# A change to a kernel

A Trainium2 kernel in raw Bass. Each change is traced through the code before it is run; then its result is given, and at the end why.

## The inputs

From the reference program:

~~~python
D_MODEL = 1024
BATCH = 1
SEQ = 256
DEPTH = 1
CHUNK = 64
Q_BLOCK = 128
A_HEADS = 8
A_HEAD_DIM = D_MODEL // 16
A_WIDTH = A_HEADS * A_HEAD_DIM
POOL_WINDOWS = (2, 4, 8, 16)
POOL_GROUPS = len(POOL_WINDOWS)
POOL_WIDTH = D_MODEL // 4
POOL_GROUP_DIM = POOL_WIDTH // POOL_GROUPS
CONV_WIDTH = D_MODEL // 4
CONV_K = 3
N_BRANCH = 3
MIX_WIDTH = A_WIDTH + POOL_WIDTH + CONV_WIDTH
D_FF = 4 * D_MODEL
RMS_EPS = 1e-6
NEG_INF = -1e30
IN_COLS = 3 * A_WIDTH + A_HEADS + POOL_WIDTH + 3 * CONV_WIDTH + N_BRANCH * D_MODEL
MIX_WIDTH_2 = D_MODEL
HEAD_DIM = 64
A_WIDTH_2 = D_MODEL // 4
B_WIDTH = D_MODEL // 2
C_WIDTH = D_MODEL // 4
A_HEADS_2 = A_WIDTH_2 // HEAD_DIM
B_HEADS = B_WIDTH // HEAD_DIM
C_GROUPS = C_WIDTH // HEAD_DIM
IN_COLS_2 = 2 * A_WIDTH_2 + 3 * B_WIDTH + 2 * C_WIDTH
CHUNK_2 = 128
MOBA_BLOCK = 256
MOBA_TOPK = 3
Q_BLK = 64
CONV_WIDTH_2 = 31
MEM_LEN = 256
X_HEADS = 4
X_HEAD_DIM = D_MODEL // X_HEADS
D_FF_2 = 4 * D_MODEL
EPS = 1e-6
def setup_inputs(seed=0):
    out = dict(first_inputs(seed))
    for name, value in second_inputs(seed + 1).items():
        if name != "x":
            out[name + "_2"] = value
    return out
def setup_inputs(seed=0):
    import zlib
    import numpy as np
    out = dict(_drawn_inputs(seed))
    spreads = {}
    factors = {'g_mix_post': 2.904,
     'g_ff_pre': 2.889,
     'g_ff_post': 3.222,
     'b_f': 64.0,
     'pool_scale': 2.904,
     'gate_ln_g_2': 14.076,
     'gate_ln_b_2': 35.165,
     'b_s_2': 25.903,
     'b_dw_2': 3.026,
     'conv_gn_b_2': 20.365,
     'conv_gn_g_2': 4.137,
     'post_ffn_g_2': 2.732}
    for name, (base, spread) in spreads.items():
        noise = np.random.default_rng([zlib.crc32(name.encode()), seed]).standard_normal(out[name].shape)
        drawn = base * np.exp(spread * noise) if base else spread * noise
        out[name] = __import__('jax').numpy.asarray(drawn.astype(out[name].dtype))
    for name, factor in factors.items():
        out[name] = (out[name] * factor).astype(out[name].dtype)
    return out
~~~

## The kernel

This version passes the check below. Parts that the changes do not touch are left out, as marked.

~~~python
from contextlib import ExitStack
import numpy as np
import concourse.bass as bass
import concourse.mybir as mybir
from concourse.alu_op_type import AluOpType as ALU
F32 = mybir.dt.float32
F32R = mybir.dt.float32r
ACT = mybir.ActivationFunctionType
AX = mybir.AxisListType
P = 128
D = 1024
S = 256
NT = S // P
KD = D // P
UK = 2
UN = 512
RING = 4
NEG = -1e30
EPS = 1e-6
NH, DH = 8, 64
XD = 256
WINDOWS = (2, 4, 8, 16)
TAPS3, TAPS31 = 3, 31
FF_STEPS = 8
FF_LEAD, FF_NEXT, FF_BANKS = (0,), (2, 6), (0, 2)
CUTS = ((0, P), (P, P + S))
DMA = 16
MIX_B_BANKS, Q2_BANKS = (0, 2), (2, 4)
FL_LO = 32
BLOCK = 32
FOLD_BANK = 7
GATE_M, GATE_F = range(2)
ROWS = (("b_ada", 2), ("g_mix_post", 0), ("b_ada", 5), ("g_ff_post", 0))
SMALL_LOADS = 5
COLUMNS = (("c", 8), ("mem_g_2", 8), ("g_mix_pre", 8), ("b_ada", 48), ("g_ff_pre", 8), ("pre_mix_g_2", 8),
           ("pre_x_g_2", 8), ("pre_ffn_g_2", 8), ("w_dw_2", 62), ("conv_w", 6), ("pool_scale", 2), ("b_dw_2", 2),
           ("conv_gn_g_2", 2), ("conv_gn_b_2", 2), ("gate_ln_g_2", 2), ("gate_ln_b_2", 2))
COL_AT = dict(zip([n for n, _ in COLUMNS], np.cumsum([0] + [k for _, k in COLUMNS]).tolist()))
N_COLS = sum(k for _, k in COLUMNS)
G_MEM, G_MIX, B_ADA, G_FF, G_MIX2, G_X2, G_FF2 = (COL_AT[n] for n in (
    "mem_g_2", "g_mix_pre", "b_ada", "g_ff_pre", "pre_mix_g_2", "pre_x_g_2", "pre_ffn_g_2"))
W_DW, W_CONV, C_POOL, C_BDW, C_GNG, C_GNB, C_LNG, C_LNB = (COL_AT[n] for n in (
    "w_dw_2", "conv_w", "pool_scale", "b_dw_2", "conv_gn_g_2", "conv_gn_b_2", "gate_ln_g_2", "gate_ln_b_2"))
FIRST, MIX_B, GATES = 0, 16, 20
BRANCH, OUT, MEM_KE, FF1 = 44, 52, 60, 62
MEM_K0, GLU2, Q2, K2, MEM_K1, GELU2, V2, MEM_V0 = 126, 130, 134, 138, 142, 144, 148, 152
OUT2, MEM_V1, XQ, XO, FF2 = 156, 164, 168, 176, 184
UNITS = 248
# ... lines 49 to 55 stand in the diff
XO_AHEAD = 4
# ... lines 57 to 63 stand in the diff
    return a % ADA_RING if a < ADA_LATE else (2, 4, 5)[(a - ADA_LATE) % 3]
def ada_loads(a):
    return sum(1 for b in range(a + 1) if ada_slot(b) == ada_slot(a))
def ada_before(a):
    return max((b for b in range(a) if ada_slot(b) == ada_slot(a)), default=None)
def unit_sources(t):
    def unit(w, r0, c0):
        return w[bass.ds(r0, UK * P), bass.ds(c0, UN)].rearrange("(k p) n -> p k n", p=P)
    def tall(w, c0):
        return [w[bass.ds(j * 2 * UK * P, 2 * UK * P), bass.ds(c0, S)].rearrange("(k p) n -> p k n", p=P) for j in range(2)]
    def slab(w, c0):
        return [unit(w, j * UK * P, c0) for j in range(RING)]
    def feed_forward(w1, w2):
        def back(i):
            return [unit(w2, i * UN + (q % 2) * UK * P, (q // 2) * UN) for q in range(RING)]
        units = slab(w1, 0)
        for i in range(FF_STEPS - 1):
            units += slab(w1, (i + 1) * UN) + back(i)
        return units + back(FF_STEPS - 1)
    units = []
    w_in = t["w_in"][0]
    for k in range(KD):
        rows = w_in[bass.ds(k * P, P), :]
        units += [rows[:, c:c + 2 * w].rearrange("p (a n) -> p a n", n=w)[:, :, 0:UN]
                  for c, w in ((0, UN), (2 * UN, UN + NH))]
    for s in range(1, 8):
        units += slab(w_in, 3 * NH * DH + NH + s * UN)
    for w in (t["w_branch"][0], t["w_out"][0]):
        units += slab(w, 0) + slab(w, UN)
    w_in2, w_xkv = t["w_in_2"][0], t["w_xkv_2"][0]
    units += tall(w_xkv, UN)
    units += feed_forward(t["w_ff1"][0], t["w_ff2"][0])
    units += slab(w_xkv, 0)
    for c0 in (2048, 512, 1024):
        units += slab(w_in2, c0)
    units += tall(w_xkv, UN + S) + slab(w_in2, 0) + slab(w_in2, 1536) + slab(w_xkv, 2 * UN)
    units += [unit(t["w_out_2"][0], k * UK * P, n * UN) for n, k in OUT2_ORDER]
    units += slab(w_xkv, 3 * UN)
    units += slab(t["w_xq_2"][0], 0) + slab(t["w_xq_2"][0], UN)
    units += [unit(t["w_xo_2"][0], k * UK * P, n * UN) for n, k in XO_ORDER]
    units += feed_forward(t["w_ff1_2"][0], t["w_ff2_2"][0])
    assert len(units) == UNITS
    return units
def ada_source(t, a):
    if a < ADA_FIRST:
        return t["w_ada_T"][bass.ds((D if a % 2 == 0 else 0) + a // 2 * P, P), :]
    if ADA_COLS <= a < ADA_LATE:
        return t["w_ada_T"][bass.ds(2 * D + (a - ADA_COLS) * P, P), :]
    k, c = (a - ADA_FIRST) % KD, (2 if a < ADA_COLS else 5) * D
    return t["w_ada"][0][bass.ds(k * P, P), c:c + D]
def gate_bank(c):
    return 2 * ((c + 1) % 2) if c else 6
def as_f32(ap):
    return ap.bitcast(F32)
def two(buf, k):
    return buf[:, k:k + 2, :]
def pair(buf, k):
    return buf[:, k:k + 2].rearrange("p a s -> p (a s)")
class Count:
    def __init__(self, sem, base):
        self.sem, self.base = sem, base
    def at(self, n):
        return self.sem, self.base + n
class Shared:
    def __init__(self, new, names):
        self.sems, self.n = {name: new(name) for name in names}, dict.fromkeys(names, 0)
    def stage(self, name, per):
        base = self.n[name]
        self.n[name] += per
        return Count(self.sems[name], base)
class Turn:
    NAMES = ("norm_squares", "norm_rstd", "normed", "turned", "turned_hi", "turned_lo", "norm_made")
    def __init__(self, shared, scaled_first, halves=(1, 1), made=0, by_tile=False):
        self.halves = halves
        self.squares = shared.stage("norm_squares", NT)
        self.rstd = shared.stage("norm_rstd", NT if scaled_first else 1)
        self.normed = shared.stage("normed", sum(halves) if scaled_first else 0)
        self.turned = shared.stage("turned", 0 if by_tile else KD // 2)
        self.hi = shared.stage("turned_hi", 0 if by_tile else KD)
        self.lo = shared.stage("turned_lo", 0 if by_tile else KD)
# ... lines 144 to 168 left out
class Attention:
    NAMES = ("scores", "logits_read", "logit_max", "exp", "exp_recip", "prob", "prob_turned", "probT",
             "attended", "attended_hi", "attended_br")
    def __init__(self, shared):
        (self.scores, self.logits, self.max, self.exp, self.recip, self.prob, self.turned, self.probT, self.out,
         self.br_hi, self.br) = (shared.stage(name, 4) for name in self.NAMES)
class Signals:
    def __init__(self, new):
# ... lines 177 to 207 left out
        self.att1, self.att2, self.cross = Attention(attentions), Attention(attentions), Attention(attentions)
# ... lines 209 to 242 left out
class Memory:
    def __init__(self, nc, ctx):
# ... lines 245 to 343 left out
        self.turned1 = [probT[:, :, 0:384]] * 4
# ... lines 345 to 378 left out
def sp_program(nc, t, out, m, s):
# ... lines 380 to 386 left out
    def load_ada(a):
        slot = ada_slot(a)
        if ada_before(a) is not None:
# ... lines 390 to 413 left out
def act_program(nc, t, m, s):
# ... lines 415 to 426 left out
    def square_sum(turn, tt, src, junk=m.junk):
# ... lines 428 to 433 left out
    def gain_hi(turn, gain, dst, pairs=range(KD // 2), ps=m.chunk_ps, single=None):
        for b in pairs:
            act.wait_ge(*turn.turned.at(b + 1))
# ... lines 437 to 440 left out
    def shifted_hi(turn, gain, shift):
        for k in range(KD):
            if k % 2 == 0:
                act.wait_ge(*turn.turned.at(k // 2 + 1))
# ... lines 445 to 491 left out
    def take_both(a, g, b, turned):
        act.wait_ge(*a.turned.at(g + 1))
        act.copy(turned, m.banks[:, b:b + 2, 0:384]).then_inc(a.probT.sem, 1)
# ... lines 495 to 513 left out
    def affine_chunk(k):
# ... lines 515 to 518 left out
        else:
            act.wait_ge(*s.xm.turned.at(1))
        affine(s.xm, k, m.h_f32[:, k, :] if k else m.x_ps(0))
    def x_copy(b):
        act.wait_ge(*s.xm.turned.at(b + 1))
# ... lines 524 to 568 left out
    def attention1(step):
        for g, at in enumerate(ATT1_AT):
            if step == at + 1:
                exponentials(s.att1, g, m.soft1[g])
            if step == at + 2:
                normalize(s.att1, g, m.soft1[g])
            if step == at + 4:
                take_both(s.att1, g, 6, m.turned1[g])
            if step == at + 5:
                attended_hi(s.att1, g, 6, g)
    for j in range(RING):
# ... lines 580 to 582 left out
        if j == ADA_UNIT - RING - MIX_B:
            ada_begin()
        attention1(j)
    for c in range(6):
        for j in range(RING):
# ... lines 588 to 595 left out
            if i == ATT1_AT[2] + 4 - RING:
# ... lines 597 to 621 left out
    for j in range(2 * RING):
        after(BRANCH + j)
        if j < NT:
            if j == 0:
                act.wait_ge(s.mem_in, DMA)
                act.wait_ge(*s.att1.scores.at(4))
# ... lines 628 to 658 left out
    def feed_forward(f, post, beside=None):
        def hidden_hi(j, w2_end, tile0):
            if w2_end is not None:
# ... lines 662 to 680 left out
        for q in range(RING):
            if f is s.ff2 and q == 0:
                act.wait_ge(s.tile0_out, 1)
                act.copy(pair(m.hid, 0), bank[0][:, :]).then_inc(s.tile_out, 1)
            if f is s.ff2 and q == 3:
                take_half(u + RING, 1, pair(m.hid, 2), s.tile_out)
            after(u + q)
        if f is s.ff2:
            squares(s.ff2t, s.post_x)
        if f is s.ff1:
# ... lines 691 to 693 left out
        for i in range(FF_STEPS - 1):
            last = i == FF_STEPS - 2
            for q in range(RING):
                after(u + q)
                if f is s.ff2 and i == q == 0:
# ... lines 699 to 709 left out
        if post.order is BY_HALF:
# ... lines 711 to 758 left out
        if step in (1, 2, 8, 9):
            g = (1, 2, 8, 9).index(step)
            exponentials(a, g, m.soft2[g])
        if step in (2, 3):
            normalize(a, step - 2, m.soft2[step - 2])
        if step in (4, 5, 13):
# ... lines 765 to 775 left out
        if step in (13, 15):
# ... lines 777 to 839 left out
    def cross_turned(h):
        act.wait_ge(*s.cross.turned.at(h + 1))
# ... lines 842 to 899 left out
def dve_program(nc, m, s):
# ... lines 901 to 951 left out
    def gain_lo(turn, gain, dst_hi, dst_lo, pairs=range(KD // 2), ps=m.chunk_ps, single=None):
# ... lines 953 to 973 left out
    def add_parts(part, banks, dst, sem):
        for i, b in enumerate(banks):
            dve.wait_ge(part, i + 1)
# ... lines 977 to 995 left out
    def folded_row(b, n, i):
        dve.wait_ge(s.row_folded, i + 1)
        dve.wait_ge(s.rows_in, 2 * DMA)
        part = m.ada_part[:, n, :]
        dve.tensor_tensor(part, bank[b][:, 0:BLOCK], m.row_cols[:, i, 0, :], ALU.add).then_inc(s.gate_row, 1)
        dve.wait_ge(s.gate_row, 3 * i + 1)
        dve.tensor_tensor(part, part, m.row_cols[:, i, 1, :], ALU.mult).then_inc(s.gate_row, 1)
# ... lines 1003 to 1006 left out
    def post_scale(post, n, tt, b, row, factor=None):
        dve.wait_ge(*post.squares.at(post.nth(n, tt)))
        cs = slice(n * UN, n * UN + UN)
        if factor is None:
# ... lines 1011 to 1056 left out
    def mix_columns(k):
        scale = m.adacol[:, KD + k:KD + k + 1]
        dve.wait_ge(s.ada_used, 2 * k + 1)
        dve.tensor_tensor(scale, scale, cols[:, G_MIX + k:G_MIX + k + 1], ALU.mult).then_inc(s.mix_cols, 1)
    def lo_half(u, i):
        dve.wait_ge(s.hi_done if i else s.hi_first, u + 1)
        dve.tensor_tensor(m.lo[:, u, i, :], m.raw[:, u, i, :], as_f32(m.hi[:, u, i, :]),
                          ALU.subtract).then_inc(s.lo_done if i else s.lo_first, 1)
    dve.wait_ge(s.silu_ok, 1)
    for dst in (m.silu_ps, m.silu_row):
        own.then(dve.transpose(dst.rearrange("p (j c) -> p j c", c=BLOCK),
                               m.silu_block[:, :].unsqueeze(2).to_broadcast([P, BLOCK, BLOCK])))
    dve.wait_ge(s.cols_in, DMA)
    b_ada = cols[:, B_ADA:B_ADA + 6 * KD].rearrange("p (a b k) -> p a b k", a=2, k=KD)
    own.then(dve.tensor_scalar(m.scale_1[:, :, :], b_ada[:, :, 1, :], 1.0, None, ALU.add))
    ada()
    mix_columns(0)
    ada()
    lo_half(0, 0)
    shifted_lo(s.xm, 0)
    lo_half(0, 1)
    ada()
    lo_half(1, 0)
    lo_half(1, 1)
    mix_columns(1)
    ada()
    for k in range(1, KD):
        lo(2 * k)
        shifted_lo(s.xm, k)
        if k < KD - 1:
            ada()
        lo(2 * k + 1)
        if k < KD - 1:
            mix_columns(k + 1)
            ada()
    dve.wait_ge(s.silu_ok, 2)
    dve.wait_ge(s.consts_ok, 1)
    dve.wait_ge(s.ident_ok, 1)
    dve.tensor_tensor(m.pick[0:2 * NH, :], m.ident[0:2 * NH, 0:NH], m.ident[0:2 * NH, NH:2 * NH],
                      ALU.add).then_inc(s.pick_ok, 1)
    dve.reciprocal(m.rcount[:, :, 0:16], m.cnt16[:, 0:2, :]).then_inc(s.rcount_ok, 1)
    dve.wait_ge(s.fl_split, 1)
    dve.tensor_tensor(m.fl_parts[:, :, FL_LO:FL_LO + 2 * NH].rearrange("p k (a h) -> p k a h", a=2),
                      m.w_fl[:, :, :].unsqueeze(2).to_broadcast([P, KD, 2, NH]),
                      as_f32(m.fl_parts[:, :, 0:2 * NH]).rearrange("p k (a h) -> p k a h", a=2),
                      ALU.subtract).then_inc(s.fl_split, 1)
    take_half(15, 1, pair(m.qT, 2), s.q_out)
    take_half(15, 3, pair(m.kT, 2), s.k_out)
    dve.wait_ge(s.v_ps, 1)
    dve.tensor_copy(m.v_tok[:, 1, :], bank[5][:, :]).then_inc(s.v_out, 1)
    after(12)
    take_half(16, 7, pair(mix, 2), s.mixA_out)
    after(13)
    rows = slice(0, 2 * NH)
    dve.wait_ge(s.fl_sum, 1)
    dve.scalar_tensor_tensor(out=m.fl_z, in0=bank[4][rows, S:2 * S], scalar=m.bf_col[rows, :], in1=m.fl_part, op0=ALU.add,
                             op1=ALU.add).then_inc(s.fl_sum, 1)
    dve.wait_ge(s.fl_sum, 2)
    dve.tensor_tensor(m.fl_z, m.fl_z, bank[4][rows, 0:S], ALU.add).then_inc(s.fl_sum, 1)
    dve.wait_ge(s.fl_sum, 3)
    dve.scalar_tensor_tensor(out=m.fl_exp, in0=m.fl_z, scalar=-1.0, in1=m.fl_z, op0=ALU.mult,
                             op1=ALU.min).then_inc(s.fl_neg, 1)
    dve.tensor_scalar(m.fl_relu, m.fl_z, -1.0, 0.0, ALU.mult, ALU.max).then_inc(s.fl_neg, 1)
    after(14)
    dve.wait_ge(s.fl_ln, 1)
    dve.wait_ge(s.fl_neg, 2)
    own.then(dve.tensor_tensor_scan(m.cum_plain, m.fl_relu, m.fl_exp, 0.0, ALU.add, ALU.add))
    dve.tensor_scalar(m.cum_rows, m.cum_plain, 8.0, None, ALU.mult).then_inc(s.cum_rows, 1)
    dve.wait_ge(s.cum_rows, 1)
    own.then(dve.tensor_copy(m.key_round[rows, :], m.cum_rows))
    dve.scalar_tensor_tensor(out=m.key_sums[rows, :], in0=as_f32(m.key_round[rows, :]), scalar=m.low_rows[rows, :],
                             in1=m.cum_rows, op0=ALU.mult, op1=ALU.add).then_inc(s.key_sums, 1)
    after(15)
    def attention1(step):
        if step == 1:
            dve.wait_ge(s.cum_ps, 1)
            dve.tensor_scalar(m.cum8[:, :, :].rearrange("p a h -> p (a h)"), bank[6][:, 0:2 * NH], -1.0, None,
                              ALU.mult).then_inc(s.cum_out, 1)
            dve.wait_ge(s.cum_out, 1)
            dve.wait_ge(s.mask_ok, 1)
# ... lines 1137 to 1143 stand in the diff
            if step == at + 5:
                attended_lo(s.att1, g, 6, g)
    for j in range(RING):
        attention1(j)
        if j == RING - 1:
            add_parts(s.mixB_part, MIX_B_BANKS, mix[:, 4:8], s.mixB_out)
        after(MIX_B + j)
    for c in range(6):
        for j in range(RING):
            i = RING * c + j
            attention1(RING + i)
            if i < 22:
                after(GATES + i)
            attended1(RING + i)
            if i >= 22:
                after(GATES + i)
            if i == 9:
                ada_turn(GATE_M)
            if i == 10:
                ada_sum(GATE_M)
            if i == 18:
                folded_row(FOLD_BANK, GATE_M, 0)
            if i == 13:
                dve.wait_ge(s.mixers_hi, 1)
                for tile in range(2):
                    ins = dve.scalar_tensor_tensor(out=m.br_lo[:, 4 + tile, :], in0=bank[7][:, tile * S:tile * S + S],
                                                   scalar=cols[:, C_POOL + tile:C_POOL + tile + 1],
                                                   in1=as_f32(m.br_hi[:, 4 + tile, :]), op0=ALU.mult, op1=ALU.subtract)
                ins.then_inc(s.mixers_br, 1)
                dve.wait_ge(s.mixers_hi, 2)
                dve.tensor_tensor(m.br_lo[:, 6:8, :], m.conv_y1, as_f32(m.br_hi[:, 6:8, :]),
                                  ALU.subtract).then_inc(s.mixers_br, 1)
    def merged_lo(n):
        for i in range(2):
            k = 4 * n + 2 * i
            dve.wait_ge(s.merged_hi, 2 * n + i + 1)
            dve.tensor_tensor(two(m.h_lo, k), m.merged_ps(n, i), as_f32(two(m.h_hi, k)),
                              ALU.subtract).then_inc(s.merged_lo, 1)
    for n in range(2):
        for br, (units, banks) in enumerate(zip(((0, 1), (2,), (3,)), BRANCH_BANKS[n])):
            for j in units:
                u = BRANCH + RING * n + j
                if j == units[-1]:
                    dve.wait_ge(s.used, u + 1)
                    dve.wait_ge(s.gates_out, 12)
                    for i, b in enumerate(banks):
                        g = pair(gates, KD * br + 4 * n + 2 * i)
                        dve.tensor_tensor(g if br else pair(m.h_f32, 4 * n + 2 * i), g, bank[b][:, :],
                                          ALU.mult).then_inc(s.gated, 1)
                    for i in range(2 if br else 0):
                        dve.wait_ge(s.gated, 6 * n + 2 * br + i + 1)
                        if br == 2:
                            dve.wait_ge(s.merged_two, 2 * n + i + 1)
                        acc = pair(m.h_f32, 4 * n + 2 * i)
                        dve.tensor_tensor(acc, acc, pair(gates, KD * br + 4 * n + 2 * i),
                                          ALU.add).then_inc(s.merged_sum if br == 2 else s.merged_two, 1)
                after(u)
                if n and j == 1:
                    merged_lo(0)
    for j in range(RING):
        if j in (2, 3):
            gain_lo(s.mem, cols[:, G_MEM:G_MEM + KD], m.memT_hi, m.memT_lo, range(2 * j - 4, 2 * j - 2))
        if j == RING - 1:
            dve.wait_ge(s.gate_row, 3)
            for tt in range(NT):
                post_scale(s.post1, 0, tt, OUT_BANKS[0][tt], m.rows[:, 0, :])
        if j == 1:
            merged_lo(1)
        if j == 2:
            spread_row(GATE_M, 0)
        after(OUT + j)
        if j == 0:
            ff_scale()
    post_scale(s.post1, 1, 0, OUT_BANKS[1][0], m.rows[:, 0, :])
    post_add(s.post1, 0, D)
    after(OUT + RING)
    after(OUT + RING + 1)
    scale_rows(s.ff1t, 0, m.x)
    post_scale(s.post1, 1, 1, OUT_BANKS[1][1], m.rows[:, 0, :])
    post_add(s.post1, 1, D)
# ... lines 1224 to 1252 left out
    def feed_forward(f, post, row, width, beside=None):
# ... lines 1254 to 1282 left out
        for q in range(RING):
            if f is s.ff2 and q in (0, 3):
                tile_hidden(q // 3)
            after(u + q)
        if f is s.ff1:
# ... lines 1288 to 1290 left out
        for i in range(FF_STEPS - 1):
            last = i == FF_STEPS - 2
            for q in range(RING):
                after(u + q)
                if f is s.ff2 and i == q == 0:
# ... lines 1296 to 1306 left out
        if post.order is BY_HALF:
# ... lines 1308 to 1394 left out
        if step in (0, 1, 6, 7):
            g = (0, 1, 6, 7).index(step)
            take_scores(a, g, pair_bank(g), pair_bank(g) + 1, m.soft2[g], False)
        if step in (2, 3, 9, 10):
# ... lines 1399 to 1406 left out
        if step in (13, 15):
# ... lines 1408 to 1495 left out
        if step in (6, 7):
# ... lines 1497 to 1540 left out
def pool_program(nc, t, m, s):
# ... lines 1542 to 1635 left out
    for tile in range(2):
# ... lines 1637 to 1641 left out
        for step in range(2 * tile + 2):
# ... lines 1643 to 1650 left out
        for rows, buf in ((slice(0, 64), low), (slice(64, P), src)):
# ... lines 1652 to 1654 left out
            if tile == 1 and buf is src:
# ... lines 1656 to 1695 left out
def pe_program(nc, m, s):
# ... lines 1697 to 1765 left out
    def values_mixer(u, k):
        slot, outs = m.slot(u), (bank[4][:, :], bank[5][:, :])
        def part(x, w, start=False, stop=False):
# ... lines 1769 to 1775 left out
        part(m.h_hi, m.hi, start=k == 0)
        part(m.h_lo, m.hi)
        pe.wait_ge(*ready(s.lo_done, s.lo_first, u, 0))
        mm = part(m.h_hi, m.lo, stop=k == KD - 1)
# ... lines 1780 to 1842 left out
    def transposes(turn, src, tt, chunks, ps=m.chunk_ps):
        for k in chunks:
            ins = pe.transpose(ps(k)[:, tt * P:tt * P + P], src[:, tt, k * P:k * P + P], m.ident[:, :])
            if tt == NT - 1 and k % 2:
                ins.then_inc(turn.turned.sem, 1)
    def turn_normed(turn, ahead=None):
# ... lines 1849 to 1866 left out
    def memory_slab(u, n, b0, after=None, beside=None):
# ... lines 1868 to 1879 left out
        for _ in range(n):
            pe.matmul(bank[0][:, 0:P], m.ones[:, :], m.ones[:, :], start=True, stop=True)
    def turn_first():
        free[2] = free[3] = s.ada_used, 2
        pe.wait_ge(s.ident_ok, 1)
        for tt in range(NT):
            for n in range(2):
                pe.wait_ge(*s.xm.scaled(tt, n))
                transposes(s.xm, m.norm, tt, range(4 * n, 4 * n + 4), m.x_ps)
        for i, b in enumerate(X_COPIES):
            free[X_BANKS[b]] = s.x_turned, i + 1
        free[X_BANKS[0]] = s.x_turned, len(X_COPIES) + 1
    pe.wait_ge(s.ones_ok, 1)
    run_up(13)
    turn_first()
    run_up(4)
    def forget_logits():
        claim(4)
        pe.wait_ge(s.fl_split, 2)
        rows = slice(0, FL_LO + 2 * NH)
        for k in range(KD):
            mm = pe.matmul(bank[4][rows, :], m.fl_parts[:, k, :], m.h_both[:, k].rearrange("p a s -> p (a s)"),
                           start=k == 0, stop=k == KD - 1)
        mm.then_inc(s.fl_ps, 1)
        free[4] = s.fl_sum, 3
    def cumulative():
        claim(6)
        pe.wait_ge(s.cum_rows, 1)
        for tt in range(NT):
            ins = pe.transpose(bank[6][:, tt * NH:tt * NH + NH], m.cum_rows[0:NH, tt * P:tt * P + P], m.ident[0:NH, 0:NH])
        ins.then_inc(s.cum_ps, 1)
        free[6] = s.cum_out, 1
    for k in range(KD):
        queries_keys(2 * k, k)
        values_mixer(2 * k + 1, k)
    free[0] = free[1] = s.q_out, 2
    free[2] = free[3] = s.k_out, 2
    free[4] = free[5] = s.v_out, 2
    forget_logits()
    free[6] = free[7] = s.mixA_out, 2
    def scores(a, g, banks, forget=False):
        for e, tt, c0, c1 in parts():
            rows = slice(64 * e, 64 * e + 64)
            mm = pe.matmul(bank[banks[e]][:, c0:c1], m.qT[rows, g, tt * P:tt * P + P], m.kT[rows, g, 0:c1 - c0],
                           start=tt == 0, stop=not forget, skip_group_check=True)
        if not forget:
            scored(a, g, banks, mm)
    def scored(a, g, banks, mm):
        mm.then_inc(a.scores.sem, 1)
        free[banks[0]] = free[banks[1]] = a.logits.at(g + 1)
    def add_sums(a, g, banks, i):
        e, tt, c0, c1 = parts()[i]
        head = 2 * g + e
        mm = pe.matmul(bank[banks[e]][:, c0:c1], m.pick[:, head:head + 1].to_broadcast([P, P]),
                       m.key_sums[:, 0:c1 - c0], start=False, stop=True, skip_group_check=True)
        if i == 3:
            scored(a, g, banks, mm)
    def turn_prob(a, g, banks, soft):
        claim(*banks)
        pe.wait_ge(*a.prob.at(g + 1))
        for e in range(2):
            for c in range(0, 3 * P, P):
                ins = pe.transpose(bank[banks[e]][:, c:c + P], soft[:, e, c:c + P], m.ident[:, :])
        ins.then_inc(a.turned.sem, 1)
        free[banks[0]] = free[banks[1]] = a.probT.at(g + 1)
    def attend(a, g, b, turned):
        claim(b)
        pe.wait_ge(*a.probT.at(g + 1))
        for e in range(2):
            vc = slice((2 * g + e) * DH, (2 * g + e) * DH + DH)
            o = bank[b][64 * e:64 * e + 64]
            pT = turned[:, e, :]
            pe.matmul(o[:, 0:S], m.v_tok[:, 0, vc], pT[:, 0:S], start=True, stop=False, skip_group_check=True)
            mm = pe.matmul(o[:, P:S], m.v_tok[:, 1, vc], pT[:, S:S + P], start=False, stop=True, skip_group_check=True)
        mm.then_inc(a.out.sem, 1)
        free[b] = a.br.at(g + 1)
    def beside1(step):
        here = ATT1_AT.index(step) if step in ATT1_AT else None
        turn = ATT1_AT.index(step - 5) if step - 5 in ATT1_AT else None
        turned = ATT1_AT.index(step - 6) if step - 6 in ATT1_AT else None
# ... lines 1960 to 1966 stand in the diff
            if i == 1 and turn is not None:
                turn_prob(s.att1, turn, (6, 7), m.soft1[turn])
            if here is None:
                return
            if i == 0:
                claim(4, 5)
                if here == 0:
                    pe.wait_ge(s.q_out, 2)
                    pe.wait_ge(s.k_out, 2)
# ... lines 1976 to 1986 stand in the diff
            free[FOLD_BANK] = s.gate_row, 1
    def attention1(step):
        if step == 2:
            cumulative()
    claim(0, 1, 2, 3)
    for j in range(RING):
        unit_both(MIX_B + j, UK * j, m.h_both, MIX_B_BANKS, j == 0, j == RING - 1).then_inc(s.used, 1)
        attention1(j)
    for i, b in enumerate(MIX_B_BANKS):
        free[b] = free[b + 1] = s.mixB_out, i + 1
    for c in range(6):
        b0 = gate_bank(c)
        claim(b0, b0 + 1)
        for j in range(RING):
            i = RING * c + j
            tokens(GATES + i, UK * j, m.h_hi, m.h_lo, b0, j == 0, j == RING - 1,
                   beside=fold_gate if i == 18 else beside1(RING + i))
            attention1(RING + i)
            if i == 13:
                claim(7)
                pe.wait_ge(s.pooled, 1)
                pe.wait_ge(s.wpool_in, 4 * DMA)
                for tile in range(2):
                    mm = pe.matmul(bank[7][:, tile * S:tile * S + S], m.wpool[:, tile, :], m.pooled[:, tile, :],
                                   start=True, stop=True)
                mm.then_inc(s.mixers_ps, 1)
                free[7] = s.mixers_br, 1
        free[b0], free[b0 + 1] = (s.gates_out, 2 * c + 1), (s.gates_out, 2 * c + 2)
    def turn_merged(n, tt):
        if tt == 0:
            claim(*MERGED_BANKS[n])
        pe.wait_ge(s.merged_sum, 2 * n + tt + 1)
        for c in range(4):
            ins = pe.transpose(m.merged_ps(n, c // 2)[:, c % 2, tt * P:tt * P + P],
                               pair(m.h_f32, 4 * n + 2 * tt)[:, c * P:c * P + P], m.ident[:, :])
            if tt == NT - 1 and c % 2:
                ins.then_inc(s.merged_turned, 1)
        if tt == NT - 1:
            for i, b in enumerate(MERGED_BANKS[n]):
                free[b] = s.merged_lo, 2 * n + i + 1
    for n in range(2):
        for br, (units, banks) in enumerate(zip(((0, 1), (2,), (3,)), BRANCH_BANKS[n])):
            claim(*banks)
            if n == 0 and br == 0:
                pe.wait_ge(*s.att1.br.at(4))
            if n == 0 and br:
                pe.wait_ge(s.mixers_br, br)
            for j in units:
                tokens(BRANCH + RING * n + j, UK * j, m.br_hi, m.br_lo, banks[0], j == units[0], j == units[-1])
                if n and j == 1:
                    turn_merged(0, 0)
                    turn_merged(0, 1)
            for i, b in enumerate(banks):
                free[b] = s.gated, 6 * n + 2 * br + i + 1
    def turn_last(i):
        if i == 1:
            turn_merged(1, 1)
    claim(*OUT_BANKS[0])
    for j in range(RING):
        pe.wait_ge(s.merged_lo, j + 1)
        tokens(OUT + j, UK * j, m.h_hi, m.h_lo, OUT_BANKS[0][0], j == 0, j == RING - 1,
               beside=turn_last if j == 1 else None)
        if j == 0:
            turn_merged(1, 0)
        if j in (1, 2):
            claim(2 * j + 2, 2 * j + 3)
            pe.wait_ge(*s.mem.normed.at(NT))
            for tt in range(NT):
                transposes(s.mem, m.mem, tt, range(4 * j - 4, 4 * j))
            free[2 * j + 2], free[2 * j + 3] = s.mem.lo.at(4 * j - 2), s.mem.lo.at(4 * j)
    claim(*OUT_BANKS[1])
    for tt in range(NT):
        for j in range(RING):
            mm = tile_of(tt, OUT + RING + j, UK * j, m.h_hi, m.h_lo, OUT_BANKS[1][0], j == 0, j == RING - 1)
            if tt == 1:
                mm.then_inc(s.used, 1)
            elif j == RING - 1:
                mm.then_inc(s.post1.ahead.sem, 1)
    for n, tt in BY_HALF:
        free[OUT_BANKS[n][tt]] = s.post1.scaled.at(s.post1.nth(n, tt))
# ... lines 2067 to 2072 left out
    def first_slab_by_tile(u0, turn):
# ... lines 2074 to 2076 left out
        def rounded(tt, chunks, w):
            pe.wait_ge(s.hi_done if w is m.hi else s.lo_done, u0 + chunks[0] // UK + 1)
            for k in chunks:
                pe.wait_ge(s.tile_hi, KD * tt + k + 1)
                mm = product(tt, k, m.h_hi, w, start=k == 0 and w is m.hi)
# ... lines 2082 to 2115 left out
    def feed_forward(f, t, post, beside=None, turn=None):
# ... lines 2117 to 2134 left out
        if f is s.ff2:
# ... lines 2136 to 2142 left out
        for i in range(FF_STEPS - 1):
# ... lines 2144 to 2146 left out
            for q in range(RING):
                unit_both(u + q, UK * q, m.h_both, FF_BANKS if i else FF_NEXT, q == 0, q == RING - 1).then_inc(s.used, 1)
                if f is s.ff2 and i == 0 and q == 1:
# ... lines 2150 to 2153 left out
        if post.order is BY_HALF:
# ... lines 2155 to 2221 left out
    def attend2(g):
        attend(s.att2, g, (7, 6, 4, 6)[g], m.turned2[g])
# ... lines 2224 to 2261 left out
        if step in (0, 1, 6, 7):
# ... lines 2263 to 2267 left out
        if step in (4, 5, 11, 13):
            turn2((4, 5, 11, 13).index(step))
        if step in (13, 15):
# ... lines 2271 to 2332 left out
    def cross_turn(h):
# ... lines 2334 to 2339 left out
        ins.then_inc(s.cross.turned.sem, 1)
# ... lines 2341 to 2404 left out
    feed_forward(s.ff2, s.ff2t, s.post_ff2, turn=turn_tile)
# ... lines 2406 to 2443 left out
~~~

## The check

Each version is built for the chip and then run in the instruction-level simulator with its race detector on. The run must end, and the outputs must be finite and agree with the reference within bounds. A version can fail by a data race, a semaphore race, a deadlock, NaN or inf, wrong values, a read of memory that it has not written, or a refusal by the build. The simulator fills memory that was never written with NaN and refuses most reads of bytes that still belong to an earlier tile.

## Change 1, to the kernel above

~~~diff
--- before.py
+++ after.py
@@ -49,7 +49,7 @@
 BRANCH_BANKS = (((2, 3), (4, 5), (0, 1)), ((6, 7), (2, 3), (4, 5)))
 MERGED_BANKS = ((0, 1), (6, 7))
 OUT_BANKS = ((0, 1), (2, 3))
-ATT1_AT = (5, 10, 15, 21)
+ATT1_AT = (5, 11, 16, 21)
 OUT2_ORDER = [(n, k) for k in (1, 0, 2, 3) for n in (0, 1)]
 OUT2_TILE = {0: 4, 1: 0, 2: 2, 3: 6}
 XO_ORDER = [(n, k) for k in range(4) for n in (0, 1)]
@@ -57,7 +57,7 @@
 X_BANKS = (7, 6, 5, 4)
 X_COPIES = (2, 3, 1)
 ADA_FIRST, ADA_COLS, ADA_LATE, ADA_UNITS, ADA_RING, ADA_UNIT = 16, 24, 40, 48, 6, 20
-ADA_EARLY = [u for u in range(ADA_UNIT, ADA_UNIT + 27) if u - ADA_UNIT not in (6, 11, 25)]
+ADA_EARLY = [u for u in range(ADA_UNIT, ADA_UNIT + 27) if u - ADA_UNIT not in (5, 11, 25)]
 def ada_at(a):
     return ADA_EARLY[a - ADA_FIRST] if a < ADA_LATE else FF1 + 24 + 16 * ((a - ADA_LATE) // 4) + 2 * ((a - ADA_LATE) % 4)
 def ada_slot(a):
@@ -1137,7 +1137,7 @@
         for g, at in enumerate(ATT1_AT):
             if step == at:
                 take_scores(s.att1, g, 4, 5, m.soft1[g], True)
-            if step == at + 2:
+            if step == at + (1 if g in (2,) else 2):
                 reciprocals(s.att1, g)
     def attended1(step):
         for g, at in enumerate(ATT1_AT):
@@ -1960,7 +1960,7 @@
         if here is None and turn is None and turned is None:
             return None
         def beside(i):
-            if turned is not None and i == (1 if turned == 2 else 0):
+            if turned is not None and i == 0:
                 if turned == 0:
                     pe.wait_ge(s.v_out, 2)
                 attend(s.att1, turned, 6, m.turned1[turned])
@@ -1976,11 +1976,13 @@
                     pe.wait_ge(s.key_sums, 1)
                     pe.wait_ge(s.pick_ok, 1)
                 scores(s.att1, here, (4, 5), True)
-            for part in ((0, 1, 2), (3,))[i] if i < 2 else ():
+            for part in ((0, 1, 2, 3), ())[i] if turn is None and i < 2 else ((0, 1, 2), (3,))[i] if i < 2 else ():
                 add_sums(s.att1, here, (4, 5), part)
         return beside
     def fold_gate(i):
         if i == 0:
+            attend(s.att1, 2, 6, m.turned1[2])
+        if i == 1:
             claim(FOLD_BANK)
             pe.wait_ge(s.consts_ok, 1)
             ada_fold(GATE_M, bank[FOLD_BANK][:, 0:BLOCK]).then_inc(s.row_folded, 1)
~~~

### Trace

1. The diff, hunk by hunk.
- `ATT1_AT` (5,10,15,21) becomes (5,11,16,21): groups 1 and 2 move one step later on PE, ACT and DVE; banks 4, 5, 6, 7, all `s.att1` counts.
- `ADA_EARLY` skips offsets (5,11,25) instead of (6,11,25): ada unit a=21 moves from unit 25 to 26.
- DVE `reciprocals` for g=2 moves to at+1.
- PE `attend` always runs at `beside(0)`.
- `add_sums`: all four parts at i=0 when `turn is None`.
- `fold_gate`: `attend(s.att1, 2, 6, ...)` at i=0, the fold into bank 7 at i=1.

2. Timetable, with step = 4 + gate index i and unit = 20 + i.

| g | scores | exp (ACT) | normalize (ACT) | take_both (ACT) | turn (PE) | attended_hi/lo | attend (PE) |
|---|---|---|---|---|---|---|---|
| 0 | 5 | 6 | 7 | 9 | 10 | 10 | 11 |
| 1 | 11 | 12 | 13 | 15 | 16 | 16 | 17 |
| 2 | 16 | 17 | 18 | 20 | 21 | 21 | 22 |
| 3 | 21 | 22 | 23 | 25 | 26 | 26 | 27 |

PE's turn stands at at+5 while ACT's `take_both` stands at at+4. That offset comes from the passing code: PE calls `beside` inside `tokens`, the others act around `after`. The ACT loop, lines 588 to 621, is mostly left out.

3. Is attend 2 lost or doubled? Step 22 is i=18, where `beside=fold_gate if i == 18`, so `beside1(22)` is never called. `fold_gate(0)` supplies attend 2 once. Attends 0, 1, 3 come from steps 11, 17, 27. `a.out` reaches 4 in order 1, 2, 3, 4.

4. `add_sums`. Steps 5 and 11 have `turn` None (0 and 6 are not in `ATT1_AT`): parts 0 to 3 at i=0, none at i=1. Steps 16 and 21 have turns 1 and 2: parts (0,1,2) then (3). Each group calls `scored` once, after `scores` opened banks 4 and 5.

5. Step 11 on PE: attend 0, then `claim(4, 5)` on `logits.at(1)`, then scores 1. Attend 0 waits `probT.at(1)`, made by `take_both` after turn 0 at step 10, already issued. DVE waits for it in `attended_lo` at its step 10 and takes scores 1 at its step 11, the same order as PE.

6. Banks 6 and 7 around i=13 (step 17). Turn 1 at step 16 sets `free[6] = free[7] = probT.at(2)`. Attend 1 at step 17 claims 6. After `tokens`, `claim(7)` waits `probT.at(2)` and the pool matmuls write bank 7. Turn 2 at step 21 claims 6 on `br.at(2)` and 7 on `mixers_br, 1`. DVE gives these at its steps 16 and 17, and PE needs them only at 21. Closed by those `free` lines.

7. Step 22: attend 2 claims 6 on `probT.at(3)`. `fold_gate(1)` claims 7, whose `free` is `probT.at(3)` from turn 2. Turn 3 at step 26 claims 7 on `gate_row, 1` and 6 on `br.at(3)`. DVE runs `attended1(21)` at i=17, after `after(37)`, waiting on attend 2 inside PE unit 38. It runs `folded_row` at i=18 after `after(38)`. With four ring slots, the low half of unit 38 is prepared some units earlier; the body of `after` is left out.

8. `reciprocals` g=2. DVE at step 16 takes scores 2 at i=12, then `after(32)`, then `attended1(16)`, which waits attend 1 at the start of PE unit 33. At i=13, `attention1(17)` runs reciprocals 2, which needs ACT's `exponentials` at step 17, then `after(33)`, then waits `mixers_hi`. Had it stayed at 18, ACT's `normalize` 2 would wait behind `mixers_hi`; at 17 it precedes that wait. Does exp 2 depend on later DVE work? On ACT it follows `attended_hi` 1 (step 16), which needs only PE's attend 1 and not DVE step 17. `recip` counts stay ordered: steps 7, 13, 17, 23. The body of `reciprocals` is left out.

9. ACT's `if i == ATT1_AT[2] + 4 - RING` moves from 15 to 16 together with `take_both` 2 (step 20). What it runs is left out. If it is the `mixers_hi` producer, does a cycle form? DVE at i=13 would wait for ACT at i=16, while ACT's `after` calls for units 33 to 35 need PE progress, and PE needs DVE's low halves of units up to about 37 from `after(33)`, already issued. `take_both` 2 needs turn 2 in unit 37, which claims 7 on `mixers_br, 1`; the producer must then stand before `take_both`, as the passing code needed with its turn 2 at step 20. The distance from DVE's i=13 grows by one unit, and the printed lines cannot settle it.

10. `ADA_EARLY`: still 24 entries; indices 0 to 4 and 6 onward are unchanged, index 5 goes 25 to 26. `ada_turn` at i=9 follows a=23 at unit 28, unchanged. SP and DVE take the position of the moved unit from `ada_at`.

11. `turned1` is one buffer for all groups. `take_both` g+1 waits `turned.at(g+2)`; that turn claimed bank 6 on `br.at(g+1)`, which follows attend g's completion.

12. Weighing. No printed line gives a race, a lost increment or a cycle. The riskiest new access is the fold into bank 7 just after turn 2, closed by `free[banks[0]] = free[banks[1]] = a.probT.at(g + 1)` with `claim(FOLD_BANK)`. The remaining risk is a deadlock in the unprinted ACT loop. The forecast is a pass.

Verdict before the run: it passes the check (chance of passing: 66 in 100).

### Result

The version passed the check.

## Why change 1 passed

A near version deadlocked:

~~~text
DeadlockException: Deadlock detected!
simulate(): machine quiescent with 24 timeline(s) still parked — deadlock:
  core 0 I-215: parked on SemWait { wait: SyncWait { sync_type: semaphore, id: 106, ant_name: Some("lo_done"), wait_mode: sem_ge_imm, wait_value: Some(43), wait_reg: None }, receive_overhead_ns: 0 }
  core 0 I-2329: parked on SemWait { wait: SyncWait { sync_type: semaphore, id: 171, ant_name: Some("attended_hi"), wait_mode: sem_ge_imm, wait_value: Some(3), wait_reg: None }, receive_overhead_ns: 7 }
[cut]
~~~

From that version to this one:

~~~diff
--- before.py
+++ after.py
@@ -1982,4 +1982,6 @@
     def fold_gate(i):
         if i == 0:
+            attend(s.att1, 2, 6, m.turned1[2])
+        if i == 1:
             claim(FOLD_BANK)
             pe.wait_ge(s.consts_ok, 1)
~~~

The change moves group 2 of `ATT1_AT` to step 16, so its PE `attend`, found by `step - 6 in ATT1_AT`, falls on step 22. Step 22 is `RING + i` with i = 18, the one unit where `beside=fold_gate if i == 18 else beside1(RING + i)` bypasses `beside1`. In the passing kernel, group 2's `attend` fell on step 21 and was not bypassed. The line `attend(s.att1, 2, 6, m.turned1[2])` in `fold_gate` supplies the skipped call.

The rule comes from the code: `Attention` stages 4 increments per semaphore, and each group's waits count on every earlier group's increment.

The near version lacks that line, so `attended` stops at 2. The message shows I-2329 parked on `attended_hi` ≥ 3, likely DVE's `attended_lo` for g = 2, since ACT's `attended_hi` for that group likely waits for the missing `attend`. DVE then issues no further `after`, and I-215, whose engine the message does not name, parks on `lo_done` ≥ 43, which means unit 42. Attend 3 at step 27 lies in unit 43, behind `turn_prob` at step 26, which claims bank 7 on `gate_row, 1` from DVE's `folded_row` at i = 18, so PE never reaches it. The Trainium skill, "Debugging Trainium Hangs", lists unsatisfiable semaphore waits as a usual cause of a hang on the chip; not run there.

The fold into bank 7 follows at i = 1, ordered by `claim(FOLD_BANK)` on `probT.at(3)`, set by `turn_prob` at step 21.

The trace in hindsight. Step 3 decided it: it saw that `fold_gate` replaces `beside1(22)` and counted four `attend` calls, at steps 11, 17, 22 and 27.

Step 8's "ACT's `normalize` 2 would wait behind `mixers_hi`" holds indirectly, through DVE: at step 18, DVE's `reciprocals` at i = 14 would stand behind DVE's `mixers_hi` wait at i = 13, and `normalize` 2, whose body is left out, likely waits for those reciprocals.

Steps 7, 8 and 9 rested on left-out lines (`after`, `reciprocals`, the ACT loop); step 9's `mixers_hi` producer and "up to about 37" were guesses. The pass settles, for the simulator, that the ACT condition moving from i = 15 to i = 16 closes no cycle.

To carry over. When a schedule table is shifted and one step of the loop uses a substitute hook in place of the usual one, list every derived step (here each entry plus 0, 5 and 6) and check whether one lands on the substituted step. Then count each staged semaphore's increments up to the total that its waits expect.
